# A change to a kernel

A Trainium2 kernel in Tile for eight cores. Each change is traced through the code before it is run; then its result is given, and at the end why.

## The inputs

From the reference program:

~~~python
D_MODEL = 1024
BATCH = 1
SEQ = 1024
DEPTH = 1
N_Q_HEADS = 8
N_KV_HEADS = 2
HEAD_DIM = 64
Q_GROUP = N_Q_HEADS // N_KV_HEADS
ATTN_WIDTH = N_Q_HEADS * HEAD_DIM
KV_WIDTH = N_KV_HEADS * HEAD_DIM
WINDOW = 128
BLOCK = 128
N_BUCKETS = 32
MAX_DISTANCE = 128
NEG_INF = -1e30
SSM_WIDTH = D_MODEL // 2
SSM_GROUP = 16
SSM_GROUPS = SSM_WIDTH // SSM_GROUP
SSM_STATE = 64
DT_MIN = 1e-3
DT_MAX = 1e-1
N_BRANCHES = 2
D_FF = 4 * D_MODEL
IN_WIDTH = ATTN_WIDTH + 2 * KV_WIDTH + SSM_WIDTH + N_BRANCHES * D_MODEL
SPLITS = (ATTN_WIDTH, ATTN_WIDTH + KV_WIDTH, ATTN_WIDTH + 2 * KV_WIDTH,
          ATTN_WIDTH + 2 * KV_WIDTH + SSM_WIDTH, ATTN_WIDTH + 2 * KV_WIDTH + SSM_WIDTH + D_MODEL)
RMS_EPS = 1e-6
kernel_name = "hybrid_swa_sink_s5_gated_block"
_drawn_inputs = setup_float32
def setup_float32(seed: int = 0) -> dict:
    key = jax.random.key(0)
    ks = jax.random.split(key, 24)
    f32 = jnp.float32
    nrm = lambda k, shape, scale: jax.random.normal(k, shape, f32) * scale
    n_idx = jnp.arange(SSM_STATE, dtype=f32)
    return {
        "x": jax.random.normal(ks[0], (BATCH, SEQ, D_MODEL), f32),
        "norm_mix_pre": 1.0 + nrm(ks[1], (DEPTH, D_MODEL), 0.05),
        "norm_mix_post": 1.0 + nrm(ks[2], (DEPTH, D_MODEL), 0.05),
        "norm_mlp_pre": 1.0 + nrm(ks[3], (DEPTH, D_MODEL), 0.05),
        "norm_mlp_post": 1.0 + nrm(ks[4], (DEPTH, D_MODEL), 0.05),
        "w_in": nrm(ks[5], (DEPTH, D_MODEL, IN_WIDTH), D_MODEL ** -0.5),
        "rel_bias": nrm(ks[6], (N_BUCKETS, N_Q_HEADS), 0.5),
        "sinks": nrm(ks[7], (DEPTH, N_Q_HEADS), 0.5),
        "lam_re": -0.5 + nrm(ks[8], (DEPTH, SSM_GROUPS, SSM_STATE), 0.02),
        "lam_im": math.pi * n_idx + nrm(ks[9], (DEPTH, SSM_GROUPS, SSM_STATE), 0.02),
        "log_dt": jax.random.uniform(ks[10], (DEPTH, SSM_GROUPS), f32,
                                     math.log(DT_MIN), math.log(DT_MAX)),
        "b_re": nrm(ks[11], (DEPTH, SSM_GROUPS, SSM_STATE, SSM_GROUP), SSM_GROUP ** -0.5),
        "b_im": nrm(ks[12], (DEPTH, SSM_GROUPS, SSM_STATE, SSM_GROUP), SSM_GROUP ** -0.5),
        "c_re": nrm(ks[13], (DEPTH, SSM_GROUPS, SSM_GROUP, SSM_STATE), SSM_STATE ** -0.5),
        "c_im": nrm(ks[14], (DEPTH, SSM_GROUPS, SSM_GROUP, SSM_STATE), SSM_STATE ** -0.5),
        "d_skip": nrm(ks[15], (DEPTH, SSM_WIDTH), 1.0),
        "w_glu": nrm(ks[16], (DEPTH, SSM_WIDTH, SSM_WIDTH), SSM_WIDTH ** -0.5),
        "w_attn_branch": nrm(ks[17], (DEPTH, ATTN_WIDTH, D_MODEL), ATTN_WIDTH ** -0.5),
        "w_ssm_branch": nrm(ks[18], (DEPTH, SSM_WIDTH, D_MODEL), SSM_WIDTH ** -0.5),
        "w_out": nrm(ks[19], (DEPTH, D_MODEL, D_MODEL), D_MODEL ** -0.5),
        "w_ff_in": nrm(ks[20], (DEPTH, D_MODEL, D_FF), D_MODEL ** -0.5),
        "w_ff_out": nrm(ks[21], (DEPTH, D_FF, D_MODEL), D_FF ** -0.5),
    }
def setup_float32(seed=0):
    import zlib
    import numpy as np
    out = dict(_drawn_inputs(seed))
    spreads = {}
    factors = {'sinks': 23.348, 'lam_re': 64.0, 'b_re': 2.729, 'b_im': 2.8, 'c_re': 2.741, 'c_im': 2.772}
    for name, (base, spread) in spreads.items():
        noise = np.random.default_rng([zlib.crc32(name.encode()), seed]).standard_normal(out[name].shape)
        drawn = base * np.exp(spread * noise) if base else spread * noise
        out[name] = __import__('jax').numpy.asarray(drawn.astype(out[name].dtype))
    for name, factor in factors.items():
        out[name] = (out[name] * factor).astype(out[name].dtype)
    return out
def setup_inputs():
    return {k: jnp.asarray(v).astype(jnp.bfloat16) for k, v in setup_float32(0).items()}
~~~

## The kernel

This version passes the check below. Parts that the changes do not touch are left out, as marked.

~~~python
import math
import numpy as np
import concourse.bass as bass
from concourse import mybir
from concourse import libnrt
F32 = mybir.dt.float32
BF = mybir.dt.bfloat16
ACT = mybir.ActivationFunctionType
ALU = mybir.AluOpType
AX = mybir.AxisListType
GROUPS = [list(range(8))]
ALL = ("core_a", "core_b", "hbm")
EPS = 1e-6
NA = 34
NJ = NA + 2
NK = NJ + 128
MAGIC = 12582912.0
TAGS = {
    "oall0": "wu", "oall1": "wq", "fb": "wg0",
    "wo0": "cw_w0", "wo1": "cw_w1", "xs": "wf2",
    "ang": "wf1", "rnd": "wf2", "o2": "x_own", "trig": "wf1b",
    "x1b": "wb", "h2": "gs", "ob": "wa", "tg2": "x_halo", "zT": "x_halo", "gw": "pr",
# ... lines 23 to 25 left out
def input_shard_spec():
    return {
        "x": (None, ALL, None), "w_ff_in": (None, None, ALL), "w_ff_out": (None, ALL, None),
        "lam_re": (None, ALL, None), "lam_im": (None, ALL, None), "log_dt": (None, ALL), "d_skip": (None, ALL),
        "b_re": (None, ALL, None, None), "b_im": (None, ALL, None, None),
        "c_re": (None, ALL, None, None), "c_im": (None, ALL, None, None),
    }
def _bf16(a):
    import ml_dtypes
    return np.asarray(a, np.float32).astype(ml_dtypes.bfloat16)
def _consts():
    ident = np.eye(128, dtype=np.float32)
    m = np.zeros(NJ, np.float32)
    off = np.zeros((128, NJ), np.float32)
# ... lines 40 to 63 left out
    for r in range(8):
        for t in range(16):
            zsel[16 * r + t, 112 + t] = 1.0
    return ident, mo, oh, halo, zsel
def kernel(tc, ins, outs):
    nc = tc.nc
# ... lines 70 to 75 left out
    x1_d = nc.dram_tensor("x1_rows", [128, 1024], BF)
    vec_d = nc.dram_tensor("bias_vec", [8, 2, 512], BF)
    NODE = libnrt.TRN2_NUM_CORES_PER_NODE
    place = {a.logical: a.pa for a in (libnrt.ArmIdentity(k, n=NODE) for k in range(NODE))}
    def engines(src, dst):
        return libnrt.get_dma_mask_from_physical(src.phys, dst.phys)
    SYNC = mybir.DependencyInfo(mybir.DependencyClass.Sync, mybir.DependencyReason.DATA)
    import contextlib
    with contextlib.ExitStack() as st:
# ... lines 85 to 87 left out
        def bank(name, dt=F32, pool=None, tag="ps", bufs=None):
            return (pool or ps_m).tile([128, 512 if dt == F32 else 1024], dt, name=name, tag=tag, bufs=bufs)
        def small(name, dt=F32):
            return bank(name, dt, tag="pg", bufs=2)
        def T(shape, dt, name):
            return cp.tile(shape, dt, name=name, tag=TAGS.get(name, name))
        def half(tags, name):
            r = []
            for i, tg in enumerate(tags):
                t = cp.tile([128, 2, 2, 8, 128], BF, name=f"{name}{i}", tag=TAGS.get(tg, tg))
                r += [t[:, 0], t[:, 1]]
            return r
        V, G, S, P = nc.vector, nc.gpsimd, nc.scalar, nc.tensor
        ET = mybir.EngineType
        st.enter_context(tc.manual_schedule(engines={ET.PE, ET.DVE, ET.Activation, ET.SP, ET.Pool}))
        x_own = T([128, 1024], BF, "x_own")
        ident = T([128, 128], BF, "ident")
        p_in = T([8, 128], BF, "p_in")
        d_in = T([4, 128], BF, "d_in")
        g_in = T([8, 128], BF, "g_in")
        gl_in = T([16, 128], BF, "gl_in")
        ldt = T([128, 4], BF, "ldt")
        nc.sync.dma_start(out=x_own[:], in_=ins["x"][0])
        nc.scalar.dma_start(out=ident[:], in_=ident_d[:, :])
        mo = T([128, 2, NJ], BF, "mo")
        nc.scalar.dma_start(out=mo[:].rearrange("p a j -> p (a j)"), in_=mo_d[:, :])
        nc.gpsimd.dma_start(out=ldt[:], in_=ins["log_dt"][0].partition_broadcast(128))
        for i, n in enumerate(("lam_im", "lam_re")):
            nc.gpsimd.dma_start(out=p_in[4 * i:4 * i + 4, :].rearrange("g (a p) -> g a p", a=2),
                                in_=ins[n][0].unsqueeze(1).to_broadcast([4, 2, 64]))
        nc.gpsimd.dma_start(out=d_in[:].rearrange("g (s c) -> g s c", s=8),
                            in_=ins["d_skip"][0].rearrange("(g c) -> g c", c=16).unsqueeze(1).to_broadcast([4, 8, 16]))
        call = T([64, 2, 64], BF, "call")
        for i, n in enumerate(("c_re", "c_im")):
            nc.gpsimd.dma_start(out=call[:, i], in_=ins[n][0].rearrange("g c p -> (g c) p"))
        for i, n in enumerate(("norm_mlp_pre", "norm_mix_post")):
            nc.gpsimd.dma_start(out=gl_in[8 * i:8 * i + 8, :], in_=ins[n][0].rearrange("(k p) -> k p", p=128))
        S.preload_act_table_set("natural_log_exp_and_others")
        pid = nc.scalar.partition_id()
# ... lines 127 to 136 left out
        wsb = T([128, 4, 1024], BF, "wsb")
        win = ins["w_in"][0]
        chain = []
        def wload(out, in_, keep=True):
            i = nc.sync.dma_start(out=out, in_=in_)
            if len(chain) >= 4:
                tc.add_manual_dep(i.ins, chain[-4].name, SYNC, reason="order of loads")
            if keep:
                chain.append(i.ins)
        def wcols(out, src, c0, n, parts):
            for a in range(parts):
                k = 8 // parts
                wload(out[:, a * k:(a + 1) * k, :],
                      src[a * k * 128:(a + 1) * k * 128, c0:c0 + n].rearrange("(k p) c -> p k c", p=128))
# ... lines 151 to 154 left out
        def wcol(out, src, c0, n, a, parts):
            k = 8 // parts
            wload(out[:, a * k:(a + 1) * k, :],
                  src[a * k * 128:(a + 1) * k * 128, c0:c0 + n].rearrange("(k p) c -> p k c", p=128))
        sk = T([128, 8], BF, "sk")
        wcol(wu, win, 768, 512, 0, 4)
        nc.sync.dma_start(out=g_in[0:8, :], in_=ins["norm_mix_pre"][0].rearrange("(k p) -> k p", p=128))
        for a in range(1, 4):
            wcol(wu, win, 768, 512, a, 4)
        nc.sync.dma_start(out=bt[:, 0], in_=ins["b_re"][0].rearrange("g p c -> p g c"))
        wcol(wkv, win, 512, 256, 0, 2)
        nc.sync.dma_start(out=bt[:, 1], in_=ins["b_im"][0].rearrange("g p c -> p g c"))
        wcol(wkv, win, 512, 256, 1, 2)
        nc.sync.dma_start(out=relb[0:32, :], in_=ins["rel_bias"][:, :])
        nc.sync.dma_start(out=oh[:], in_=oh_d[:, :])
        wcol(wq, win, 0, 512, 0, 4)
        nc.sync.dma_start(out=sk[:], in_=ins["sinks"][0].partition_broadcast(128))
        wcol(wq, win, 0, 512, 1, 4)
        wcol(wq, win, 0, 512, 2, 4)
        def tt(eng, out, a, b, op):
            return eng.tensor_tensor(out, a, b, op)
# ... lines 176 to 186 left out
        def warm(n):
            wmp = small("wmp")
            for _ in range(n):
                P.matmul(wmp[:], wz[:, 0:128], wz[:], start=True, stop=True)
# ... lines 191 to 197 left out
        for m in range(4):
            G.tensor_copy(zg[:, :, 112:128].rearrange("p g (c m) -> p g c m", m=4)[:, :, :, m],
                          ident[0:64, 16 * m:16 * m + 16].rearrange("p (g c) -> p g c", g=4))
        G.tensor_copy(zt[:, :, 48:64], ident[:].rearrange("p (t c) -> p t c", t=8))
        V.memset(epst[:], EPS)
        V.memset(lnhalf[:], math.log(0.5))
        V.memset(relb[32:33, :], 1.0)
# ... lines 205 to 214 left out
        V.memset(bvec[:, :, 384:512], 0.0)
        junk = T([128, 1024], BF, "junk")
        dt = T([128, 4], F32, "dt")
        ss = T([128, 2], F32, "rs_ss")
        rs = T([128, 1], F32, "rs")
        sv = T([128, 1], F32, "rs_v")
        ptp = bank("ptp")
        P.matmul(ptp[:, 0:8], p_in[:], ident[0:8, 0:8], start=True, stop=True)
        gtp = bank("gtp")
        P.matmul(gtp[:, 0:8], g_in[:], ident[0:8, 0:8], start=True, stop=True)
        tp = bank("xT_tp", BF)
        for k in range(8):
            P.transpose(tp[:, 128 * k:128 * k + 128], x_own[:, 128 * k:128 * k + 128], ident[:])
        pt = T([128, 8], F32, "pt")
        gpre = T([128, 8], F32, "gpre")
# ... lines 230 to 236 left out
        mag = T([128, 4, NA], F32, "mag")
        V.scalar_tensor_tensor(junk[:, 512:1024], x_own[:, 512:1024], 1.0, x_own[:, 512:1024], ALU.mult, ALU.mult, accum_out=ss[:, 1:2])
        V.tensor_scalar(sv[:], ss[:, 1:2], 1.0 / 1024, EPS, ALU.mult, ALU.add)
        S.activation(junk[:, 0:512], x_own[:, 0:512], ACT.Square, accum_out=ss[:, 0:1])
        S.activation(dt[:], ldt[:], ACT.Exp)
        S.activation(rs[:], ss[:, 0:1], ACT.Ln, bias=sv[:], scale=1.0 / 1024)
# ... lines 243 to 252 left out
        for q in range(2):
            c = slice(512 * q, 512 * q + 512)
            V.tensor_scalar(xs[:, c], x_own[:, c], rs[:], None, ALU.mult)
        V.tensor_scalar(tw[:], phi[:], MAGIC, MAGIC, ALU.add, ALU.subtract)
        V.tensor_copy(gpre[:], gtp[:, 0:8])
        tt(V, phi[:], phi[:], tw[:], ALU.subtract)
# ... lines 259 to 261 left out
        for k in range(8):
            P.transpose(tps[:, 128 * k:128 * k + 128], xs[:, 128 * k:128 * k + 128], ident[:])
        warm(2)
        for q in range(2):
# ... lines 266 to 270 left out
        CS = T([128, 2, 4, 128], F32, "CS")
# ... lines 272 to 274 left out
        TWO_PI = 2 * math.pi * (1 - 1e-6)
        for g in range(4):
            V.scalar_tensor_tensor(ang[:, g, 0:NJ], mo[:, 0, 0:NJ], phi[:, g:g + 1], mo[:, 1, 0:NJ], ALU.mult, ALU.add)
        V.tensor_scalar(rnd[:, :, 0:NJ], ang[:, :, 0:NJ], MAGIC, MAGIC, ALU.add, ALU.subtract)
        tt(V, ang[:, :, 0:NJ], ang[:, :, 0:NJ], rnd[:, :, 0:NJ], ALU.subtract)
        S.activation(trig[:], ang[:, :, 0:NJ], ACT.Sin, scale=TWO_PI)
        up = [bank(f"up{g}") for g in range(4)]
        for k in range(8):
            for g in range(4):
                P.matmul(up[g][:, 0:128], wu[:, k].rearrange("p (c m) -> p m c", m=4)[:, g], hT[:, k, :], start=(k == 0), stop=(k == 7))
        sm = T([128, 12, 4], F32, "sm")
        ar, ai, den, t0, t1, fr, fi, nr = [sm[:, i, :] for i in range(8)]
        tt(V, t0, lr, lr, ALU.mult)
        tt(V, t1, li, li, ALU.mult)
        tt(V, den, t0, t1, ALU.add)
        V.reciprocal(den, den)
        a8, r8 = ang[:, :, NJ:NK], rnd[:, :, NJ:NK]
        for g in range(4):
            G.tensor_scalar(a8[:, g], k8[:], phi[:, g:g + 1], None, ALU.mult)
        G.tensor_scalar(r8[:, 0:2], a8[:, 0:2], MAGIC, MAGIC, ALU.add, ALU.subtract)
        u_own = T([128, 4, 8, 16], BF, "u_own")
        for g in range(4):
            S.copy(u_own[:, g], up[g][:, 0:128].rearrange("p (k s) -> p s k", s=8))
        inc = cu.remote_dma_broadcast_einops(uT[:], u_own[:].rearrange("p g s k -> p g (s k)"), remote_sem=cu.sems[0],
                                             rearrange="R (S c) g t -> S (g c) R t", sizes=dict(c=16))
        cu.wait_inc(cu.sems[0], inc, acquire=[uT[:]])
        G.tensor_scalar(r8[:, 2:4], a8[:, 2:4], MAGIC, MAGIC, ALU.add, ALU.subtract)
        tt(G, a8, a8, r8, ALU.subtract)
        warm(1)
        ctp = bank("ctp")
        for i in range(2):
            for h in range(2):
                P.matmul(ctp[64 * h:64 * h + 64, 64 * i:64 * i + 64], call[:, i, :], ident[0:64, 0:64], start=True, stop=True)
        bb = small("bb")
        for h in range(2):
            P.matmul(bb[64 * h:64 * h + 64, 0:128], ident[0:64, 0:64], bt[:].rearrange("p a g c -> p (a g c)"), start=True, stop=True)
        cT = T([128, 2, 4, 16], F32, "cT")
        S.copy(cT[:].rearrange("p a g c -> p (a g c)"), ctp[:, 0:128])
        pw = T([128, 4, NA], F32, "pw")
        tt(V, pw[:], trig[:, :, 0:NA], mag[:], ALU.mult)
        glp_ = bank("glate")
        P.matmul(glp_[:, 0:16], gl_in[:], ident[0:16, 0:16], start=True, stop=True)
        P.matmul(glp_[:, 16:20], d_in[:], ident[0:4, 0:4], start=True, stop=True)
        kp1 = bank("kp1")
        for k in range(8):
# ... lines 320 to 336 left out
        def query(ks):
            for k in ks:
                P.matmul(qp[:], hT[:, k, :], wq[:, k, :], start=(k == 0), stop=(k == 7))
# ... lines 340 to 344 left out
        tt(V, ai, m1, trig[:, :, NA + 1], ALU.mult)
        V.tensor_scalar(nr, ar, -1.0, None, ALU.add)
        tt(V, fi, ai, lr, ALU.mult)
        tt(V, t1, ai, li, ALU.mult)
        tt(V, t0, nr, lr, ALU.mult)
        tt(V, ar, nr, li, ALU.mult)
        tt(V, fr, t0, t1, ALU.add)
        tt(V, fi, fi, ar, ALU.subtract)
        tt(V, fr, fr, den, ALU.mult)
# ... lines 354 to 362 left out
        tt(V, ft[:, 1], A1, b8(fi), ALU.mult)
        tt(V, F1[:], F1[:], ft[:, 0], ALU.add)
        tt(V, F2[:], F2[:], ft[:, 1], ALU.subtract)
        bx = lambda a, n: a.unsqueeze(3).to_broadcast([128, 4, n, 16])
        by = lambda a, n: a.unsqueeze(2).to_broadcast([128, 4, n, 16])
        BR, BI = [bb[:, 64 * i:64 * i + 64].rearrange("p (g c) -> p g c", g=4) for i in range(2)]
# ... lines 369 to 371 left out
        tt(G, w1[:], bx(Q2, 9), by(cT[:, 1], 9), ALU.mult)
        tt(G, Epad[:, :, 7:16, :], w0[:], w1[:], ALU.add)
        G.tensor_copy(Rt[:, :, 1:128], mag[:, :, 24:25].to_broadcast([128, 4, 127]))
        W2, V1, V2 = [[T([128, 4, 8, 16], BF, f"{n}{i}") for i in range(2)] for n in ("W2", "V1", "V2")]
# ... lines 376 to 380 left out
        tt(V, V1[1][:], bx(F2[:], 8), by(BI, 8), ALU.mult)
        tt(V, Bpad[:, :, 7, :], V1[0][:, :, 7, :], V1[1][:, :, 7, :], ALU.add)
        V.tensor_scalar(F2[:], F2[:], -1.0, None, ALU.mult)
        tt(V, V2[0][:], bx(F1[:], 8), by(BI, 8), ALU.mult)
        tt(V, V2[1][:], bx(F2[:], 8), by(BR, 8), ALU.mult)
        wgr = T([128, 4, 512], BF, "wgr")
        own_rows = lambda n, g: ins[n][0].rearrange("(r g c) o -> g r c o", g=4, c=16)[g]
        wcol(wq, win, 0, 512, 3, 4)
        wcol(wg[0], win, 1280, 512, 0, 4)
# ... lines 390 to 404 left out
        for a in range(2):
            wload(wab[64 * a:64 * a + 64], ins["w_attn_branch"][0][256 * a:256 * a + 256].rearrange("(j d) c -> d j c", d=64))
        def vtrans(i, v):
            vp = bank(f"vp{i}")
            for g in range(4):
                for w in range(2):
                    P.matmul(vp[:, 128 * g:128 * g + 128], v[w][:, g].rearrange("p s c -> p (s c)"), ident[:], start=(w == 0), stop=(w == 1))
            vt = T([128, 4, 128], BF, f"Vt{i}")
            S.copy(fl(vt[:]), vp[:])
            return vt
        def vmul(i):
            vv = bank(f"v{i}p")
            for g in range(4):
                P.matmul(vv[:, 128 * g:128 * g + 128], Vt[i][:, g, :], U[:, g, :], start=True, stop=True)
            return vv
        S.activation(Ct, a8, ACT.Sin, scale=TWO_PI / 2)
        S.activation(Ct, Ct, ACT.Square)
        Vt = [vtrans(0, V1)]
        S.activation(St, a8, ACT.Sin, scale=TWO_PI)
        U = T([128, 4, 128], BF, "U")
        for gh in range(2):
# ... lines 426 to 432 left out
            V.tensor_copy(U[:, 2 * gh:2 * gh + 2, :].rearrange("p g k -> p (g k)"), Up[:, 0:256])
        V.tensor_scalar(Ct, Ct, -2.0, 1.0, ALU.mult, ALU.add)
        Vt.append(vtrans(1, V2))
        dg = T([128, 4, 128], BF, "dg")
        for g in range(4):
            S.activation(dg[:, g, :], ident[:], ACT.Copy, scale=dcol[:, g:g + 1])
        query(range(2, 4))
        v1p = vmul(0)
# ... lines 441 to 448 left out
        for g in range(4):
            for i in range(2):
                for q in range(4):
                    s = 2 * q + i
                    P.matmul(tz[32 * q:32 * q + 32, 128 * g:128 * g + 128], Bpad[:, g, 7 - i:9 - i, :].rearrange("p s c -> p (s c)"),
                             Epad[:, g, 7 - s:15 - s, :].rearrange("p s c -> p (s c)"), start=(i == 0), stop=False)
            P.matmul(tz[:, 128 * g:128 * g + 128], dg[:, g, :], ident[:], start=False, stop=True)
        S.copy(fl(Mt[:]), tz[:])
        qkp = bank("qkp", BF)
        for i in range(2):
            P.transpose(qkp[:, 512 + 128 * i:640 + 128 * i], kv[i][:, 0:128], ident[:])
        for j in range(4):
            P.transpose(qkp[:, 128 * j:128 * j + 128], q_sb[:, j].rearrange("p a d -> p (a d)"), ident[:])
        qT = T([128, 4, 128], BF, "qT")
        S.copy(fl(qT[:]), qkp[:, 0:512])
# ... lines 464 to 469 left out
        tt(V, wb[:], r3(v2p[:]), St, ALU.mult)
        tt(V, wa[:], wa[:], wb[:], ALU.add)
        gs = T([128, 4, 128], F32, "gs")
        V.tensor_tensor_scan(fl(gs[:]), fl(Rt[:]), fl(wa[:]), 0.0, ALU.mult, ALU.add)
        tt(V, gc[:, :, 1:128], gs[:, :, 0:127], Ct[:, :, 0:127], ALU.mult)
        tt(V, gg[:, :, 1:128], gs[:, :, 0:127], St[:, :, 0:127], ALU.mult)
        hs = lambda h: slice(64 * h, 64 * h + 64)
        gt = T([128, 2, 2, 512], BF, "gt")
        def gate(gp, i, h, ms=range(4)):
            for m in ms:
                ch = 4 * (i % 2) + m
                for k in range(8):
                    P.matmul(gp[:, 64 * ch:64 * ch + 64], wg[i][:, k, 128 * m:128 * m + 128], hT[:, k, hs(h)], start=(k == 0), stop=(k == 7))
        def gate_t(i, h, gp):
            S.activation(gt[:, i, h, :], gp[:], ACT.Tanh, scale=0.5)
        gaA = small("gaA")
        gaB = small("gaB")
        sinks = T([128, 8], F32, "sinks")
        nsinks = T([128, 8], F32, "nsinks")
# ... lines 489 to 491 left out
        nm = T([128, 8], F32, "nm")
        sums = T([128, 8], F32, "sums")
        es = T([128, 8], F32, "es")
        pr = T([128, 4, 2, 256], BF, "pr")
        sp = [None] * 4
        def biases(n):
            sp[n] = bank(f"sp{n}")
            for i in range(2):
                for r in range(4):
                    P.matmul(sp[n][32 * r:32 * r + 32, 256 * i:256 * i + 256], flip, bias[:, 2 * n + i, :, 96 - 32 * r:224 - 32 * r],
                             start=(i == 0), stop=False)
        def logits(n):
            for i in range(2):
                P.matmul(sp[n][:, 256 * i:256 * i + 256], qT[:, 2 * (n % 2) + i, :], kT[:, n // 2, :], start=False, stop=(i == 1))
        def rowmax(n):
            c = slice(2 * n, 2 * n + 2)
            V.tensor_reduce(mx[:, c], sp[n][:].rearrange("p (a k) -> p a k", a=2), AX.X, ALU.max)
            V.scalar_tensor_tensor(nm[:, c], mx[:, c], -1.0, nsinks[:, c], ALU.mult, ALU.min)
        def exps(n):
            for h in (2 * n, 2 * n + 1):
                S.activation(pr[:, h % 4, h // 4, :], sp[n][:, 256 * (h % 2):256 * (h % 2) + 256], ACT.Exp, bias=nm[:, h:h + 1], accum_out=sums[:, h:h + 1])
        def normalise(a):
            c = slice(4 * a, 4 * a + 4)
            tt(V, es[:, c], sinks[:, c], nm[:, c], ALU.add)
            S.activation(es[:, c], es[:, c], ACT.Exp)
            tt(V, sums[:, c], sums[:, c], es[:, c], ALU.add)
            V.reciprocal(sums[:, c], sums[:, c])
            for j in range(4):
                h = j + 4 * a
                V.tensor_scalar(pr[:, j, a, :], pr[:, j, a, :], sums[:, h:h + 1], None, ALU.mult)
        for n in range(4):
            biases(n)
# ... lines 524 to 541 left out
        zTv = zT[:].rearrange("p (k t) -> p t k", t=8)
        for q in range(2):
            for t in range(4 * q, 4 * q + 4):
                for i in range(2):
                    for r in range(2):
                        P.matmul(zp[q][32 * r:32 * r + 32, 128 * (t % 4):128 * (t % 4) + 128], zt[:, t, 48 - 16 * i:80 - 16 * i],
                                 z[:, 2 * r + i, :], start=(i == 0), stop=(i == 1))
        V.tensor_scalar(zTv[:, 0:4, :], zp[0][0:64, :].rearrange("p (t k) -> p t k", t=4), 0.5, None, ALU.mult)
        S.activation(zTv[:, 4:8, :], zp[1][0:64, :].rearrange("p (t k) -> p t k", t=4), ACT.Copy, scale=0.5)
        inc = cu.remote_dma_broadcast_einops(zr[:], zT[:], remote_sem=cu.sems[2], rearrange="R (g c) (S t) -> S (R c) g t",
                                             sizes=dict(g=4, c=16, t=128))
        cu.wait_inc(cu.sems[2], inc, acquire=[zr[:]])
        xch.close()
        for n in range(1, 4):
            rowmax(n)
        gate(gaA, 0, 0, range(1, 4))
        gate(gaB, 0, 1)
        gate(gaA, 1, 0)
        gate(gaB, 1, 1)
        glp = bank("glp")
        for m in range(4):
            for k in range(4):
                P.matmul(glp[:, 128 * m:128 * m + 128], wglu[:, k, 128 * m:128 * m + 128], zr[:, k, :], start=(k == 0), stop=(k == 3))
        for n in range(3):
            exps(n)
        gate_t(0, 0, gaA)
        normalise(0)
        exps(3)
        normalise(1)
        gate_t(0, 1, gaB)
        tg = T([128, 4, 128], BF, "tg")
        S.activation(fl(tg[:]), glp[:], ACT.Tanh)
        z2 = T([128, 4, 128], BF, "z2")
        V.scalar_tensor_tensor(fl(z2[:]), fl(tg[:]), 1.0, fl(zr[:]), ALU.add, ALU.mult)
        mg = T([128, 2, 512], BF, "mg")
        def ssm_branch(h):
            yb = bank(f"ys{h}")
            for ch in range(8):
                for g in range(4):
                    P.matmul(yb[:, 64 * ch:64 * ch + 64], wsb[:, g, 128 * ch:128 * ch + 128], z2[:, g, hs(h)], start=(g == 0), stop=(g == 3))
            return yb
        def ssm_gate(h, yb):
            V.scalar_tensor_tensor(mg[:, h, :], gt[:, 1, h, :], 1.0, yb[:], ALU.add, ALU.mult)
        gsA = small("gsA")
        gate(gsA, 2, 0)
        prT = T([128, 2, 2, 4, 128], BF, "prT")
        for i in range(2):
            pp = bank(f"pp{i}", BF)
            for a in range(2):
                for j in range(4):
                    n = a * 4 + j
                    P.transpose(pp[:, 128 * n:128 * n + 128], pr[:, j, a, 128 * i:128 * i + 128], ident[:])
            for a in range(2):
                (S.copy if a else V.tensor_copy)(prT[:, i, a].rearrange("p j t -> p (j t)"), pp[:, 512 * a:512 * a + 512])
        ysA = ssm_branch(0)
        ysB = ssm_branch(1)
        ma = T([128, 2, 512], BF, "ma")
        aT = T([128, 2, 4, 64], BF, "aT")
        def attn_branch(h, q, yb):
            for i in range(4):
                ch = 4 * q + i
                for j in range(4):
                    P.matmul(yb[:, 64 * i:64 * i + 64], wab[:, j, 128 * ch:128 * ch + 128], aT[:, h, j, :], start=(j == 0), stop=(j == 3))
        def merge(h, q, yb):
            c = slice(256 * q, 256 * q + 256)
            V.scalar_tensor_tensor(ma[:, h, c], gt[:, 0, h, c], 1.0, yb[:, 0:256], ALU.add, ALU.mult)
            tt(V, mg[:, h, c], mg[:, h, c], ma[:, h, c], ALU.add)
        gsB = small("gsB")
        gate(gsB, 2, 1)
        op = bank("op")
        for h in range(2):
            for a in range(2):
                for i in range(2):
                    P.matmul(op[64 * a:64 * a + 64, 256 * h:256 * h + 256], kv[i][:, 128 + 64 * a:192 + 64 * a], prT[:, i, a, :, hs(h)],
                             start=(i == 0), stop=(i == 1))
        for h in range(2):
            V.tensor_copy(aT[:, h].rearrange("p j t -> p (j t)"), op[:, 256 * h:256 * h + 256])
        gate(gsA, 3, 0)
        gate_t(1, 0, gsA)
        ssm_gate(0, ysA)
        for q in range(2):
            yb = bank(f"yaA{q}")
            attn_branch(0, q, yb)
            merge(0, q, yb)
        gate(gsB, 3, 1)
        gate_t(1, 1, gsB)
        ssm_gate(1, ysB)
        S.preload_act_table_set("natural_log_exp_and_others")
        gq = T([128, 128], BF, "gq")
        zsel = T([128, 240], BF, "zsel")
        wo = [T([128, 2, 1024], BF, f"wo{i}") for i in range(4)]
        wf1 = T([128, 8, 512], BF, "wf1")
        wf2 = T([128, 4, 1024], BF, "wf2")
        for a in range(3):
            wload(wo[a][:], ins["w_out"][0][256 * a:256 * a + 256].rearrange("(k p) c -> p k c", p=128))
        for k in range(2):
            wload(wo[3][:, k, :], ins["w_out"][0][768 + 128 * k:896 + 128 * k])
        wcols(wf1, ins["w_ff_in"][0], 0, 512, 4)
        def load_f2(a):
            wload(wf2[:, a, :], ins["w_ff_out"][0][128 * a:128 * a + 128])
        for a in range(2):
            load_f2(a)
        onesb = T([128, 128], BF, "onesb")
        V.memset(onesb[:], 1.0)
        sqv = junk[:].rearrange("p (h k t) -> p h k t", h=2, k=8)
        gw = T([128, 2, 8, 64], F32, "gw")
        roh = T([128, 2, 64], F32, "roh")
        h2 = T([128, 2, 8, 64], BF, "h2")
        wop = [[None, None], [None, None]]
        def w_out(h, q, ks):
            if 0 in ks:
                wop[h][q] = bank(f"wop{h}{q}")
            for i in range(4):
                for k in ks:
                    ch = 4 * q + i
                    P.matmul(wop[h][q][:, 64 * i:64 * i + 64], wo[k // 2][:, k % 2, 128 * ch:128 * ch + 128], mg[:, h, 64 * k:64 * k + 64],
                             start=(k == 0 and i == 0), stop=(k == 7 and i == 3))
        def squares(h, q):
            S.activation(sqv[:, h, 4 * q:4 * q + 4, :].rearrange("p k t -> p (k t)"), wop[h][q][:, 0:256], ACT.Square)
        def post_weight(h, q):
            tt(V, gw[:, h, 4 * q:4 * q + 4, :], wop[h][q][:, 0:256].rearrange("p (k t) -> p k t", k=4),
               gpost[:, 4 * q:4 * q + 4].unsqueeze(2).to_broadcast([128, 4, 64]), ALU.mult)
        def token_scale(h):
            ssb = small(f"ssb{h}")
            for k in range(8):
                P.matmul(ssb[:, 0:64], onesb[:], sqv[:, h, k, :], start=(k == 0), stop=(k == 7))
            S.activation(roh[:, h], ssb[:, 0:64], ACT.Ln, bias=epst[:], scale=0.25 / 1024)
            S.activation(roh[:, h], roh[:, h], ACT.Exp, bias=lnhalf[:], scale=-0.5)
        def residual(h, i, eng):
            c = slice(2 * i, 2 * i + 2)
            tt(eng, gw[:, h, c, :], gw[:, h, c, :], roh[:, h].unsqueeze(1).to_broadcast([128, 2, 64]), ALU.mult)
            return tt(eng, h2[:, h, c, :], gw[:, h, c, :], xT[:, c, hs(h)], ALU.add)
        def wf1_weight(k):
            if 1 < k < 6:
                V.tensor_scalar(wf1[:, k, :], wf1[:, k, :], gmlp[:, k:k + 1], None, ALU.mult)
            else:
                S.activation(wf1[:, k, :], wf1[:, k, :], ACT.Copy, scale=gmlp[:, k:k + 1])
        h2a = [T([128, 4, 8, 128], BF, f"h2a{h}") for h in range(2)]
        coll = contextlib.ExitStack()
        cc = coll.enter_context(tc.collective(replica_groups=GROUPS, shared_outs=[a[:] for a in h2a], sems=8))
        for q in range(2):
            w_out(0, q, range(4))
        for q in range(2):
            w_out(0, q, range(4, 6))
        for q in range(2):
            w_out(0, q, range(6, 7))
        for q in range(2):
            w_out(0, q, range(7, 8))
        squares(0, 0)
        squares(0, 1)
        post_weight(0, 0)
        post_weight(0, 1)
        yaB = [bank("yaB0"), bank("yaB1")]
        attn_branch(1, 0, yaB[0])
        token_scale(0)
        attn_branch(1, 1, yaB[1])
        for k in range(2):
            wf1_weight(k)
        merge(1, 0, yaB[0])
        residual(0, 0, V)
        merge(1, 1, yaB[1])
        residual(0, 1, V)
        after_h2 = residual(0, 3, G).ins
        residual(0, 2, V)
        for q in range(2):
            w_out(1, q, range(4))
        for q in range(2):
            w_out(1, q, range(4, 8))
            squares(1, q)
        for k in range(6, 1, -1):
            wf1_weight(8 - k)
        wf1_weight(7)
        post_weight(1, 0)
        post_weight(1, 1)
        gs1 = T([128, 16], F32, "gs1")
        gsum = T([128, 128], F32, "gsum")
        blk = T([128, 8], F32, "blk")
        vals = T([128, 8], F32, "vals")
        V.tensor_reduce(gs1[:], ident[:].rearrange("p (e t) -> p t e", e=8), AX.X, ALU.add)
        V.tensor_copy(gsum[:].rearrange("p (e t) -> p e t", e=8), gs1[:].unsqueeze(1).to_broadcast([128, 8, 16]))
        V.tensor_reduce(blk[:], ident[:].rearrange("p (b t) -> p b t", b=8), AX.X, ALU.add)
        fb = T([128, 4, 8, 8, 16], BF, "fb")
        fps = {}
        def ff1(h, k, m):
            if k == 0:
                fps[m] = bank(f"f{h}{m}")
            P.matmul(fps[m][:], wf1[:, k, 128 * m:128 * m + 128], h2a[h][:, k // 2, :, 64 * (k % 2):64 * (k % 2) + 64],
                     start=(k == 0), stop=(k == 7))
        def exchange(h):
            for i in range(4):
                sem, o = cc.sems[4 * h + i], h2a[h][:, i]
                inc = cc.remote_dma_broadcast_einops(o, h2[:, h, 2 * i:2 * i + 2, :].rearrange("p a t -> p (a t)"), remote_sem=sem,
                                                     repeat="R p f -> S p R f")
                cc.wait_inc(sem, inc, acquire=[o])
        exchange(0)
        for a in range(2, 4):
            i = nc.sync.dma_start(out=wf2[:, a, :], in_=ins["w_ff_out"][0][128 * a:128 * a + 128])
            tc.add_manual_dep(i.ins, after_h2.name, SYNC, reason="behind the exchange")
        nc.sync.dma_start(out=gq[:], in_=ins["norm_mlp_post"][0].rearrange("(e c) -> e c", e=8).unsqueeze(1).to_broadcast([8, 16, 128]))
        wload(zsel[:], zsel_d[:, :])
        for h in range(2):
            for k in range(6):
                for m in range(4):
                    ff1(h, k, m)
                if (h, k) == (0, 1):
                    token_scale(1)
                    for i in range(4):
                        residual(1, i, V)
                    exchange(1)
                    coll.close()
                    S.activation(junk[:], h2[:].rearrange("p h k t -> p (h k t)"), ACT.Square)
                if (h, k) == (1, 0):
                    x1p = small("x1p", BF)
                    for k in range(8):
                        for h in range(2):
                            P.transpose(x1p[64 * h:64 * h + 64, 128 * k:128 * k + 128], h2[:, h, k, :], ident[:])
                    ss3 = small("ss3")
                    for k in range(8):
                        for h in range(2):
                            P.matmul(ss3[64 * h:64 * h + 64, 0:1], sqv[:, h, k, :], onesb[:, 0:1], start=(k == 0), stop=(k == 7))
                    x1 = T([128, 1024], BF, "x1b")
                    S.copy(x1[:], x1p[:])
                    x1q = T([128, 8, 128], BF, "x1q")
                    nc.sync.dma_start(out=x1_d[:, :], in_=x1[:])
                    for b in range(8):
                        nc.sync.dma_start(out=x1q[:, b, :], in_=x1_d[16 * b:16 * b + 16, :].rearrange("t (e c) -> e t c", e=8))
                    me = T([128, 1], F32, "me")
                    e2 = T([128, 1], F32, "e2")
                    V.tensor_scalar(me[:], ss3[:, 0:1], 1.0 / 1024, EPS, ALU.mult, ALU.add)
                    V.tensor_scalar(e2[:], me[:], me[:], EPS, ALU.mult, ALU.mult)
                    V.tensor_scalar(vals[:], blk[:], e2[:], None, ALU.mult)
                if (h, k) == (1, 4):
                    vlp = small("vlp")
                    P.matmul(vlp[:, 0:8], gsum[:], vals[:], start=True, stop=True)
                    vq = T([128, 8], F32, "vq")
                    V.tensor_copy(vq[:], vlp[:, 0:8])
            for m in range(4):
                ff1(h, 6, m)
                ff1(h, 7, m)
                fa = T([128, 512], BF, f"fa{m % 2}")
                S.activation(fa[:], fps[m][:], ACT.Relu)
                fv = fa[:].rearrange("p (r b t) -> p b r t", r=8, b=4)
                tt(V, fb[:, m, 4 * h:4 * h + 4], fv, fv, ALU.mult)
        early.close()
        ps_o = st.enter_context(tc.psum_pool(name="ps_o", bufs=4, reuse_waits="tile"))
        ps_e = st.enter_context(tc.psum_pool(name="ps_e", bufs=4, reuse_waits="tile"))
        fT = half(FT, "fT")
        fr_ = half(FR, "fr")
        v2 = lambda a: a.rearrange("p a r t -> p (a r t)")
        fT = [v2(a)[:, 1024 * i:1024 * i + 1024] for a in fT for i in range(2)]
        fr_ = [v2(a)[:, 1024 * i:1024 * i + 1024] for a in fr_ for i in range(2)]
        ov = outs[0][0].rearrange("(r b t) c -> b r t c", r=8, b=8)
        outp = cp.tile([128, 8, 1024], BF, name="outp", tag="wgB")
        s4 = T([128, 8], F32, "s4")
        fsum = T([128, 2, 128], F32, "fsum")
        r4 = T([128, 8], F32, "r4")
        o2 = T([128, 8, 128], F32, "o2")
        ob = T([128, 8, 128], BF, "ob")
        ND = 4
        def exchange_f(b, c):
            if b < ND:
                inc = cc.remote_dma_broadcast_einops(fr_[b].rearrange("p (r c) -> p r c", r=8), fT[b], remote_sem=cc.sems[b],
                                                     rearrange="R (S t) (e c) -> S (e t) R c", sizes=dict(t=16, e=8), local_sem=cc.sems[16])
            else:
                inc = cc.remote_dma_broadcast_einops(fr_[b][:, c], fT[b][:, c], remote_sem=cc.sems[b], rearrange="R (S p) f -> S (R p) f",
                                                     sizes=dict(p=16), local_sem=cc.sems[16])
            sends.append(G.remote_dma_broadcast_local_sem_inc)
            return inc
        sends = []
        tots = {b: [] for b in range(8)} | {3: [0], 4: [1], 5: [2], 6: [3], 7: [4, 5]}
        obs = {b: [] for b in range(8)} | {4: [0], 5: [1], 6: [2], 7: [3]}
        def ffn2(b):
            inc = 0
            for n in range(2):
                o = bank(f"o{b}{n}", F32, ps_o)
                for m in range(4):
                    P.matmul(o[:], fb[:, m, b].rearrange("p s t -> p (s t)"), wf2[:, m, 512 * n:512 * n + 512], start=(m == 0), stop=(m == 3))
                c = slice(512 * n, 512 * n + 512)
                if n == 0:
                    (V.tensor_copy if b >= ND else S.copy)(fT[b][:, c], o[:])
                    for j in obs[b]:
                        scaled(j)
                        gather(j)
                    if b == 7:
                        fold(4)
                        fold(5)
                    if b == 7:
                        inc += exchange_f(b, c)
                else:
                    S.copy(fT[b][:, c], o[:])
                    inc += exchange_f(b, c if b == 7 else slice(0, 1024))
            cc.wait_inc(cc.sems[b], inc, acquire=[fr_[b]])
            if 2 <= b < 6:
                fold(b - 2)
            for j in tots[b]:
                total(j)
        def fold(b):
            if b < ND:
                f = fsum[:, b % 2, :]
                V.tensor_reduce(f, fr_[b].rearrange("p (r c) -> p c r", r=8), AX.X, ALU.add)
            else:
                t = bank(f"fin{b}", F32, ps_e)
                f = t[:, 0:128]
                for i in range(2):
                    for q in range(4):
                        e = 2 * q + i
                        P.matmul(t[32 * q:32 * q + 32, 0:128], zsel[:, 112 - 16 * i:144 - 16 * i], fr_[b][:, 128 * e:128 * e + 128],
                                 start=(i == 0), stop=(i == 1))
            S.activation(junk[:, 0:128], f, ACT.Square, accum_out=s4[:, b:b + 1])
            tt(V, o2[:, b, :], f, gq[:], ALU.mult)
        def total(b):
            t = bank(f"tot{b}", F32, ps_e)
            P.matmul(t[:, 0:1], gsum[:], s4[:, b:b + 1], start=True, stop=True)
            c = r4[:, b:b + 1]
            S.activation(c, t[:, 0:1], ACT.Ln, bias=vq[:, b:b + 1], scale=1.0 / 1024)
            S.activation(c, c, ACT.Exp, scale=-0.5)
        def scaled(b):
            c = r4[:, b:b + 1]
            V.scalar_tensor_tensor(ob[:, b, :], o2[:, b, :], c, x1q[:, b, :], ALU.mult, ALU.add)
        def gather(b):
            sem, done = cc.sems[8 + b], cc.sems[16]
            for arm in tc.SwitchCoreId([ET.Pool, ET.SP], n=NODE):
                rank = arm.logical % 8
                first = arm.logical - rank
                home = place[first]
                mask = engines(arm.pa, home)
                move = bass.RemoteDMATransfer(dma_engine_mask=mask, pieces=[
                    ([bass.Src(ob[16 * e:16 * e + 16, b, :])],
                     [bass.Dst(outp[16 * rank:16 * rank + 16, b, 128 * e:128 * e + 128], rid=home.rid, pnc=home.pnc, write_sem=sem.sem)])
                    for e in range(8)])
                cc.remote_dma_fused([move], local_sem=done)
                if b == 7:
                    cc.wait_inc(done, 8 * bin(mask).count("1") + sum(sends), acquire_for_writing=[ob[:], *fT], block_collective=True)
                if rank == 0:
                    cc.wait_inc(sem, sum(bin(engines(place[first + r], home)).count("1") for r in range(8)), acquire=[outp[:, b]])
                    nc.sync.dma_start(out=ov[b], in_=outp[:, b, :])
        with tc.collective(replica_groups=GROUPS, shared_outs=[*fr_, outp[:]], sems=17) as cc:
            for b in range(8):
                ffn2(b)
            for b in (4, 5):
                scaled(b)
                gather(b)
            for b in (6, 7):
                fold(b)
                total(b)
                scaled(b)
                gather(b)
~~~

## The check

Each version is built for the chip and then run in the instruction-level simulator with its race detector on. The run must end, and the outputs must be finite and agree with the reference within bounds. A version can fail by a data race, a semaphore race, a deadlock, NaN or inf, wrong values, a read of memory that it has not written, or a refusal by the build. The simulator fills memory that was never written with NaN and refuses most reads of bytes that still belong to an earlier tile. Tile gives a tile its slot at its first write; tiles of one tag take their slots in the order in which the code first writes them, while other ready work may be reordered; a deadlock over slots is found when the kernel is built.

## Change 1, to the kernel above

~~~diff
--- before.py
+++ after.py
@@ -639,8 +639,7 @@
         wcols(wf1, ins["w_ff_in"][0], 0, 512, 4)
         def load_f2(a):
             wload(wf2[:, a, :], ins["w_ff_out"][0][128 * a:128 * a + 128])
-        for a in range(2):
-            load_f2(a)
+        load_f2(0)
         onesb = T([128, 128], BF, "onesb")
         V.memset(onesb[:], 1.0)
         sqv = junk[:].rearrange("p (h k t) -> p h k t", h=2, k=8)
@@ -701,8 +700,8 @@
         residual(0, 0, V)
         merge(1, 1, yaB[1])
         residual(0, 1, V)
-        after_h2 = residual(0, 3, G).ins
-        residual(0, 2, V)
+        residual(0, 3, G)
+        after_h2 = residual(0, 2, V).ins
         for q in range(2):
             w_out(1, q, range(4))
         for q in range(2):
@@ -714,9 +713,9 @@
         post_weight(1, 0)
         post_weight(1, 1)
         gs1 = T([128, 16], F32, "gs1")
-        gsum = T([128, 128], F32, "gsum")
+        gsum = T([128, 128], BF, "gsum")
         blk = T([128, 8], F32, "blk")
-        vals = T([128, 8], F32, "vals")
+        vals = T([128, 8], BF, "vals")
         V.tensor_reduce(gs1[:], ident[:].rearrange("p (e t) -> p t e", e=8), AX.X, ALU.add)
         V.tensor_copy(gsum[:].rearrange("p (e t) -> p e t", e=8), gs1[:].unsqueeze(1).to_broadcast([128, 8, 16]))
         V.tensor_reduce(blk[:], ident[:].rearrange("p (b t) -> p b t", b=8), AX.X, ALU.add)
@@ -734,11 +733,16 @@
                                                      repeat="R p f -> S p R f")
                 cc.wait_inc(sem, inc, acquire=[o])
         exchange(0)
-        for a in range(2, 4):
+        for a in range(1, 4):
             i = nc.sync.dma_start(out=wf2[:, a, :], in_=ins["w_ff_out"][0][128 * a:128 * a + 128])
             tc.add_manual_dep(i.ins, after_h2.name, SYNC, reason="behind the exchange")
         nc.sync.dma_start(out=gq[:], in_=ins["norm_mlp_post"][0].rearrange("(e c) -> e c", e=8).unsqueeze(1).to_broadcast([8, 16, 128]))
         wload(zsel[:], zsel_d[:, :])
+        x1p = small("x1p", BF)
+        def rows(h):
+            for k in range(8):
+                P.transpose(x1p[64 * h:64 * h + 64, 128 * k:128 * k + 128], h2[:, h, k, :], ident[:])
+        rows(0)
         for h in range(2):
             for k in range(6):
                 for m in range(4):
@@ -749,25 +753,19 @@
                         residual(1, i, V)
                     exchange(1)
                     coll.close()
-                    S.activation(junk[:], h2[:].rearrange("p h k t -> p (h k t)"), ACT.Square)
                 if (h, k) == (1, 0):
-                    x1p = small("x1p", BF)
-                    for k in range(8):
-                        for h in range(2):
-                            P.transpose(x1p[64 * h:64 * h + 64, 128 * k:128 * k + 128], h2[:, h, k, :], ident[:])
-                    ss3 = small("ss3")
-                    for k in range(8):
-                        for h in range(2):
-                            P.matmul(ss3[64 * h:64 * h + 64, 0:1], sqv[:, h, k, :], onesb[:, 0:1], start=(k == 0), stop=(k == 7))
+                    rows(1)
                     x1 = T([128, 1024], BF, "x1b")
                     S.copy(x1[:], x1p[:])
+                    ss3 = T([128, 1], F32, "ss3")
+                    S.activation(junk[:], x1[:], ACT.Square, accum_out=ss3[:])
                     x1q = T([128, 8, 128], BF, "x1q")
                     nc.sync.dma_start(out=x1_d[:, :], in_=x1[:])
                     for b in range(8):
                         nc.sync.dma_start(out=x1q[:, b, :], in_=x1_d[16 * b:16 * b + 16, :].rearrange("t (e c) -> e t c", e=8))
                     me = T([128, 1], F32, "me")
                     e2 = T([128, 1], F32, "e2")
-                    V.tensor_scalar(me[:], ss3[:, 0:1], 1.0 / 1024, EPS, ALU.mult, ALU.add)
+                    V.tensor_scalar(me[:], ss3[:], 1.0 / 1024, EPS, ALU.mult, ALU.add)
                     V.tensor_scalar(e2[:], me[:], me[:], EPS, ALU.mult, ALU.mult)
                     V.tensor_scalar(vals[:], blk[:], e2[:], None, ALU.mult)
                 if (h, k) == (1, 4):
@@ -792,7 +790,7 @@
         fr_ = [v2(a)[:, 1024 * i:1024 * i + 1024] for a in fr_ for i in range(2)]
         ov = outs[0][0].rearrange("(r b t) c -> b r t c", r=8, b=8)
         outp = cp.tile([128, 8, 1024], BF, name="outp", tag="wgB")
-        s4 = T([128, 8], F32, "s4")
+        s4 = T([128, 8], BF, "s4")
         fsum = T([128, 2, 128], F32, "fsum")
         r4 = T([128, 8], F32, "r4")
         o2 = T([128, 8, 128], F32, "o2")
~~~

### Trace

1. The hunks, in order.
- `load_f2(0)` replaces the loop over two: wf2 row 1 leaves the early chain of loads.
- `after_h2` becomes the instruction `residual(0, 2, V)` on Vector instead of `residual(0, 3, G)` on Pool; the issue order of the two stays.
- `gsum` and `vals` go from F32 to BF ([128,128] and [128,8], tags of their own names unless TAGS, partly left out, maps them).
- The late wf2 loop runs over a = 1, 2, 3.
- `x1p` (tag "pg", bufs=2) is made before the ff loop, and `rows(0)` transposes half 0 into it there.
- The Square over h2 into junk at (0,1) is removed; at (1,0) `rows(1)` fills half 1; the PSUM `ss3` becomes an SBUF F32 [128,1] tile filled by `accum_out` of a Square of x1 into junk.
- `me` reads `ss3[:]`.
- `s4` becomes BF [128,8].

2. wf2 loads. Before: a = 0, 1 early, a = 2, 3 late. After: a = 0 early, a = 1, 2, 3 late. Every row 0..3 is written once. Does the chain break? `wload` adds a dependency on `chain[-4]` and appends; one entry fewer shifts which load the next `wload(zsel...)` waits on. With wf2 row 0 last, `chain[-4]` is three loads earlier, and that is an older SP DMA whose increment comes regardless of the new code. wf2 is read first in `ffn2`, long after, through `wf2[:, m, ...]`, which Tile orders by the tile's accesses. Tag "wf2" is shared with xs and rnd; the first write remains `load_f2(0)`, in the same place. That closes.

3. `after_h2`. `residual` returns `tt(eng, h2[...], ...)`, so `.ins` exists for Vector too. The SP DMAs for a = 1, 2, 3 wait for that Vector add. Does the add depend on anything those DMAs or later SP work produce? It needs `gw`, `roh` and `xT`, and gw needs `wop[0]`, which needs wo loads queued on SP earlier. No cycle. The SP queue then carries gq, zsel and later x1_d; none is needed by residual(0, 2). The edge is from a later instruction to an earlier one. Closed.

4. `gsum` and `vals` in BF. gsum is written by `V.tensor_copy` of gs1 broadcast: gs1 sums identity columns over e, so gs1[p,t] is 1 where p % 16 == t, exact in bf16. Then gsum[p, j] = 1 where p%16 == j%16. vals = blk * e2 with e2 about EPS·me, so near 1e-6 times the row mean square; bf16 has the exponent range of fp32, so no underflow. Relative error at most 2^-9 on vq, a bias term that is EPS-sized. vq sits beside `t/1024` in the Ln, where t is the sum of squares of the MLP output; with ff values of order one the bias is negligible. Matmul `vlp` has both operands BF, `tot` has gsum BF and s4 BF: each pair agrees. Before, both were F32. Are other readers of gsum left? Only `vlp` and `total`, both covered.

5. s4 in BF. It is written by `S.activation(junk[:, 0:128], f, ACT.Square, accum_out=s4[:, b:b + 1])`. Is a bf16 accumulator output legal? The output is rounded once at the write. The check lists "low-precision accumulation" as a builder refusal, so the question is whether the builder rejects a BF `accum_out`. No printed passing line has one: `ss` F32, `sums` F32, and s4 formerly F32. The guard would most naturally concern vector reductions such as `tensor_reduce` into bf16; whether it also covers the accumulator of ScalarE is not visible in the code. This stays a real, unresolved risk. For values: each partial is a sum of 128 squares with relative error up to 2^-9, averaged over 8 partials, then to the power -0.5, about 0.1% at most; small against the bf16 output.

6. Alignment of s4: column b lies at byte 2b, a multiple of the element size 2, which is what an SBUF operand needs. Columns 0..7 are each written by fold(b) before total(b): b = 0..3 through `fold(b - 2)` at b = 2..5, 4 and 5 at b == 7, and 6, 7 in the last loop. `tots` gives total(0) at b=3 after fold(1), total(1) at b=4, total(2) at 5, total(3) at 6 (fold(3) at b=5), total(4), total(5) at 7. All writes precede.

7. `x1p` in tag "pg", two slots. The order of first writes in "pg": ... gsA, gsB, ssb0 (token_scale(0)), x1p (rows(0)), ssb1 (token_scale(1) at (0,1)), then vlp at (1,4). Before: ssb0, ssb1, x1p, ss3, vlp. Now x1p takes the slot of gsB after its last reader gate_t(1,1,gsB), issued long before. ssb1 takes the slot of ssb0, read by the Ln in token_scale(0), also past. vlp then takes ssb1's slot, released by the Ln in token_scale(1) at (0,1), before (1,4). With x1p held from before the loop through (1,0), only ssb1 needs a slot in between: one held, one free. No cycle.

8. Is PE held up? `rows(0)` is on PE before ff1(0,0,·); it reads h2[:, 0, k, :], written by residuals (0,0..3), all issued before. residual(0,3,G) on Pool is included in Tile's dependency. PE waits on h2 half 0, which ff1(0,...) needs anyhow through the exchange. exchange(0) only reads h2, so no conflict.

9. `rows(0)` writes partitions 0-63, `rows(1)` partitions 64-127, of one bank: BF [128,1024] is 2048 bytes, one bank. Do the transposes clear what the other half wrote? The Trainium skill on PSUM says bits are cleared per bank × quadrants written, and only bits, not data; halves sit in quadrants 0-1 and 2-3. Transposes overwrite, so nothing accumulates. Output 128 wide, even, aligned. in_ h2[:, h, k, :] is [128 × 64] and output [64 × 128]: same call as before. Inner loops: formerly `for k` / `for h` inside the ff loop rebound k and h. At (1,0) they ended with k=7, h=1; the following `if (h, k) == (1, 4)` was tested with k = 7 and skipped, the outer for then rebound. Now `rows` has a local k and its own h parameter; at (1,0) k stays 0, and (1,4) is met on its own trip. Nothing changes after.

10. rows(1) at (1,0) reads h2 half 1, written by residual(1, 0..3, V) at (0,1). All issued earlier. ff1 at (1,0) is issued before rows(1), no conflict.

11. ss3. `S.activation(junk[:], x1[:], ACT.Square, accum_out=ss3[:])`: x1 row p is token row 64h + t with all 1024 features, so the sum over the free dim is the per-token sum of squares. Before, the matmul of sqv with ones summed over features on partitions and k, giving token 64h + t. Same quantity. x1 is BF of h2, which is BF: identical values. Is `accum_out` cleared first? The earlier lines use `accum_out=ss[:, 0:1]` with no memset. ss3 is written whole, [128,1] F32, before `me`.

12. junk and sqv. sqv views junk; squares(0..1) and token_scale(1) at (0,1) read sqv half 1 before the new Square at (1,0) writes junk. Ordered by Tile. The removed Square had only the removed ss3 matmuls as readers. onesb remains used by token_scale. x1 tag is "wb"; its S.copy write is at the same place. The new ss3 tile is 4 bytes under its own name unless TAGS says otherwise; gsum, vals and s4 shrink by 256, 16 and 16 bytes, so space does not grow.

13. Act order: S.copy then Square on x1, a same-engine read after write that Tile synchronises. The x1_d DMA also only reads x1. Both are reads, so no race.

14. Weighing. No race, slot cycle or unwritten read was found; the values move by well under a percent in the affected scales. The riskiest new access is the bf16 `accum_out=s4[:, b:b + 1]`, legal to the engine by the Trainium skill, its only threat being a refusal by the builder for low-precision accumulation. Second is `x1p` held across token_scale(1), closed by the count in step 7. The forecast is a pass, with a refusal by the build as the main alternative.

Verdict before the run: it passes the check (chance of passing: 77 in 100).

### Result

The version was refused by the build.

~~~text
ValueError: Not accumulating in float32! This might be a precision bug. Fix or silence `with nc.allow_low_precision(reason=...):`
~~~

## Trying a fix

Step 5 found it: "Not accumulating in float32!" fits `accum_out=s4[:, b:b + 1]` with `s4` in BF, the only accumulator or reduction output that the change narrowed. `ss3`, `gs1`, `blk` and `fsum` stay F32. A repair accumulates in F32 and rounds separately for the BF matmul with `gsum`.

~~~diff
--- before.py
+++ after.py
@@ -791,5 +791,6 @@
         ov = outs[0][0].rearrange("(r b t) c -> b r t c", r=8, b=8)
         outp = cp.tile([128, 8, 1024], BF, name="outp", tag="wgB")
-        s4 = T([128, 8], BF, "s4")
+        s4 = T([128, 8], F32, "s4")
+        s4b = T([128, 8], BF, "s4b")
         fsum = T([128, 2, 128], F32, "fsum")
         r4 = T([128, 8], F32, "r4")
@@ -848,7 +849,8 @@
             S.activation(junk[:, 0:128], f, ACT.Square, accum_out=s4[:, b:b + 1])
             tt(V, o2[:, b, :], f, gq[:], ALU.mult)
+            V.tensor_copy(s4b[:, b:b + 1], s4[:, b:b + 1])
         def total(b):
             t = bank(f"tot{b}", F32, ps_e)
-            P.matmul(t[:, 0:1], gsum[:], s4[:, b:b + 1], start=True, stop=True)
+            P.matmul(t[:, 0:1], gsum[:], s4b[:, b:b + 1], start=True, stop=True)
             c = r4[:, b:b + 1]
             S.activation(c, t[:, 0:1], ACT.Ln, bias=vq[:, b:b + 1], scale=1.0 / 1024)
~~~

The accumulator is F32 again, as in the passing kernel, and the Vector copy rounds each finished column before `total(b)` reads it, so both matmul operands remain BF. The copy waits only for a Square issued before it, which closes no cycle. The new 16-byte tile fits within the 256 bytes that `gsum` gave up. What remains is a fault elsewhere in the change that the build refusal hid, such as `x1p` held across `token_scale(1)`. Chance of passing: 85 in 100.

The patched version passed the check.

The run confirms that the build accepts the version once `s4` is F32, and that the check passes with `s4b` in BF as the matmul operand; the patched version was not run on a chip. The patch cures the fault for the check. It gives up the narrow `s4` and adds one Vector copy in each `fold`, eight in all. The other hunks passed together with it, none tested alone. The message also offers `nc.allow_low_precision(reason=...)` around the activation.

## Why change 1 failed

The rule comes from the message: the builder refuses an `accum_out` of a ScalarE activation whose dtype is not float32 unless it stands inside `nc.allow_low_precision(reason=...)`. The same `accum_out=` line was safe before the change, because its column was F32. The Trainium skill's page on ScalarE activation tables says the engine adds fp32 results into its accumulator, so the refusal is the builder's precision guard over the output's dtype. Rounding in a separate copy is no accumulation.

On a chip. The build refuses this version, so no program exists and nothing reaches a chip.

The trace in hindsight. Step 5 reached the place and even asked "whether the builder rejects a BF `accum_out`", then supposed that the guard "would most naturally concern vector reductions such as `tensor_reduce` into bf16". Nothing printed supports that narrowing. The words "low-precision accumulation", which the step cites from the check, do not stand in the check as printed, which names "a refusal by the build". Still, `accum_out` is an accumulation by name, and the step itself noted that the accumulator outputs of the passing kernel (`ss`, `sums`, `s4`) were F32. Step 14 took a bf16 accumulator output as legal to the engine by the Trainium skill; the page on activation tables says that bf16 or fp32 and the accumulator output work the same whichever table is read. Step 14 then called the write legal on that ground and forecast a pass.

Step 4 takes `e2` to be about EPS times `me`; `V.tensor_scalar(e2[:], me[:], me[:], EPS, ALU.mult, ALU.mult)` gives EPS times the square of `me`. Steps 4 and 5 put the relative error of a rounding to bf16 at 2^-9; with 8 significant bits, rounding to nearest can err by up to 2^-8, so the scale in step 5 can move by about 0.2%, not 0.1%. The patched version still rounds these sums to bf16, in `s4b`, and its values passed.

Step 12 says that `squares` reads `sqv`; it writes it, and `token_scale` reads it.

The trace named no other fault, and the run of the patched version showed none.

To carry over. When a change narrows a tile's dtype, look for every accumulation that writes the tile, each `accum_out=` among them: the build refuses an `accum_out` of a ScalarE activation whose dtype is not float32 unless it stands inside `nc.allow_low_precision`, as it refused this bf16 output. Accumulate in F32 and round in a separate copy where a bf16 operand is wanted.
